# A change to a kernel

A Trainium2 kernel in raw Bass. Each change is traced through the code before it is run; then its result is given, and at the end why.

## The inputs

From the reference program:

~~~python
D_MODEL = 1024
BATCH = 1
SEQ = 256
DEPTH = 2
HEAD_DIM = 64
MOBA_HEADS = 4
MOBA_BLOCK = 256
MOBA_TOPK = 3
SWA_Q_HEADS = 4
SWA_KV_HEADS = 2
SWA_WINDOW = 128
DIFF_HEADS = 4
DIFF_V_DIM = 2 * HEAD_DIM
A_Q = MOBA_HEADS * HEAD_DIM
B_Q = SWA_Q_HEADS * HEAD_DIM
B_KV = SWA_KV_HEADS * HEAD_DIM
C_QK = DIFF_HEADS * 2 * HEAD_DIM
C_V = DIFF_HEADS * DIFF_V_DIM
N_BRANCH = 3
SPLIT_SIZES = (A_Q, A_Q, A_Q, B_Q, B_KV, B_KV, C_QK, C_QK, C_V, N_BRANCH * D_MODEL)
IN_COLS = A_Q * 3 + B_Q + 2 * B_KV + 2 * C_QK + C_V + N_BRANCH * D_MODEL
D_FF = 2816
FFN_HALF = 0.5
ROPE_THETA = 10000.0
Q_BLOCK = 128
EPS = 1e-6
NEG = -1e30
kernel_name = "hybrid_moba_swa_diff_macaron"
_drawn_inputs = setup_inputs
def setup_inputs(seed: int = 0) -> dict:
    key = jax.random.key(seed)
    ks = jax.random.split(key, 32)
    L, D, F, dh = DEPTH, D_MODEL, D_FF, HEAD_DIM
    def w(k, shape, fan_in):
        return jax.random.normal(k, shape, jnp.float32) * fan_in ** -0.5
    def gain(k, shape):
        return 1.0 + 0.02 * jax.random.normal(k, shape, jnp.float32)
    def small(k, shape, sc):
        return sc * jax.random.normal(k, shape, jnp.float32)
    return {
        "x": jax.random.normal(ks[0], (BATCH, SEQ, D), jnp.float32),
        "ffn1_norm": gain(ks[1], (L, D)),
        "ffn1_w_gate": w(ks[2], (L, D, F), D),
        "ffn1_w_up": w(ks[3], (L, D, F), D),
        "ffn1_w_down": w(ks[4], (L, F, D), F),
        "mix_norm": gain(ks[5], (L, D)),
        "w_in": w(ks[6], (L, D, IN_COLS), D),
        "moba_q_norm": gain(ks[7], (L, dh)),
        "moba_k_norm": gain(ks[8], (L, dh)),
        "swa_q_norm": gain(ks[9], (L, dh)),
        "swa_k_norm": gain(ks[10], (L, dh)),
        "swa_sinks": small(ks[11], (L, SWA_Q_HEADS), 0.5),
        "diff_q_norm": gain(ks[12], (L, dh)),
        "diff_k_norm": gain(ks[13], (L, dh)),
        "diff_lambda_q1": small(ks[14], (L, dh), 0.1),
        "diff_lambda_k1": small(ks[15], (L, dh), 0.1),
        "diff_lambda_q2": small(ks[16], (L, dh), 0.1),
        "diff_lambda_k2": small(ks[17], (L, dh), 0.1),
        "diff_subln": gain(ks[18], (L, DIFF_V_DIM)),
        "w_branch_a": w(ks[19], (L, A_Q, D), A_Q),
        "w_branch_b": w(ks[20], (L, B_Q, D), B_Q),
        "w_branch_c": w(ks[21], (L, C_V, D), C_V),
        "w_out": w(ks[22], (L, D, D), D),
        "ffn2_norm": gain(ks[23], (L, D)),
        "ffn2_w_gate": w(ks[24], (L, D, F), D),
        "ffn2_w_up": w(ks[25], (L, D, F), D),
        "ffn2_w_down": w(ks[26], (L, F, D), F),
    }
def setup_inputs(seed=0):
    import zlib
    import numpy as np
    out = dict(_drawn_inputs(seed))
    spreads = {}
    factors = {'ffn1_norm': 3.959,
     'moba_q_norm': 8.0,
     'moba_k_norm': 8.0,
     'swa_q_norm': 8.0,
     'swa_k_norm': 8.0,
     'swa_sinks': 200.0,
     'diff_q_norm': 5.961,
     'diff_k_norm': 5.378,
     'diff_subln': 14.348,
     'ffn2_norm': 5.393}
    for name, (base, spread) in spreads.items():
        noise = np.random.default_rng([zlib.crc32(name.encode()), seed]).standard_normal(out[name].shape)
        drawn = base * np.exp(spread * noise) if base else spread * noise
        out[name] = __import__('jax').numpy.asarray(drawn.astype(out[name].dtype))
    for name, factor in factors.items():
        out[name] = (out[name] * factor).astype(out[name].dtype)
    return out
~~~

## The kernel

This version passes the check below. Parts that the changes do not touch are left out, as marked.

~~~python
from contextlib import ExitStack
import numpy as np
import concourse.bass as bass
from concourse import mybir
F32 = mybir.dt.float32
F32R = mybir.dt.float32r
I32 = mybir.dt.int32
ALU = mybir.AluOpType
ACT = mybir.ActivationFunctionType
AXIS_X = mybir.AxisListType.X
P = 128
S = 256
HALVES = S // P
D = 1024
KB = D // P
# ... lines 16 to 18 left out
DH = 64
# ... lines 20 to 22 left out
SCALE = DH ** -0.5
LAM_INIT = [0.8 - 0.6 * float(np.exp(-0.3 * layer)) for layer in range(DEPTH)]
QA, KA, VA, QB, KBC, VB, QC, KC, VC, GATES = 0, 256, 512, 768, 1024, 1152, 1280, 1792, 2304, 2816
GATE_ORDER = (0, 1, 2, 4, 3, 5)
PROJ = [(QC, 512), (KC, 512), (VC, 512), (QA, 512), (VA, 512), (KBC, 256)] + [(GATES + 512 * g, 512) for g in GATE_ORDER]
RING = 6
# ... lines 29 to 41 left out
ROPE_GAIN, LAM_VEC, SINK = 0, 6 * DH, 10 * DH
# ... lines 43 to 45 left out
SLOTS = [16, 20, 24, 27, 30, 33, 36, 39, 42, 45]
# ... lines 47 to 52 left out
PER_LAYER = {
# ... lines 54 to 62 left out
    "probs_copied": 8, "context_done": 8, "context_read": 8, "context_high": 4, "subln_squares": 1, "subln_ready": 1,
    "lambda_sums": 1, "lambda_exps": 1,
}
CREDIT = {"pair_used": RING, "low_ready": 2 * RING}
def ring_slots(items, mix_first, mix_items):
    full_rounds = next(a for a in range(mix_items // RING, -1, -1)
                       if (mix_items - RING * a) % (RING - 1) == 0)
    short_rounds = (mix_items - RING * full_rounds) // (RING - 1)
    slots = [n % RING for n in range(mix_first)]
    first = mix_first % RING
    order = [(first + k) % RING for k in range(RING)]
    slots += order[:-1] * short_rounds + order * full_rounds
    slots += [(first + k) % RING for k in range(items - len(slots))]
    assert slots[-1] == RING - 1
# ... lines 77 to 82 left out
def build(nc, a):
    ctx = ExitStack()
    with ctx:
        def sb(name, shape, dt=F32):
            return ctx.enter_context(nc.sbuf_tensor(name, shape, dt))
        raw = sb("raw", [P, RING, 2048])
        w_high = sb("w_high", [P, RING, 1024], F32R)
        w_low = sb("w_low", [P, RING, 1024], F32R)
        x = sb("x", [P, HALVES, D])
        xT = sb("xT", [P, KB, 2, S], F32R)
        xT_high, xT_low = xT[:, :, 0], xT[:, :, 1]
        oT_high = sb("oT_high", [P, KB, S], F32R)
        oT_low = sb("oT_low", [P, KB, S], F32R)
        gates = sb("gates", [P, HALVES, 3 * D])
        values = sb("values", [P, HALVES, 896])
        o_nat = sb("o_nat", [P, HALVES, D])
        work = sb("work", [P, 2048])
        silu, hidden, gate_scaled, up_sum = (work[:, 512 * n:512 * n + 512].rearrange("p (f s) -> p f s", f=2) for n in range(4))
        norm_row = sb("norm_row", [P, S])
        qk_raw = [work[:, 1024 * b:1024 * b + 1024].rearrange("p (t c) -> p t c", t=HALVES) for b in range(2)]
        merged = work[:, :].rearrange("p (t c) -> p t c", t=HALVES)
        roped = o_nat[:, :, 0:512]
# ... lines 105 to 110 stand in the diff
        trig = sb("trig", [P, 2, HALVES, DH])
        gains_all = sb("gains_all", [P, DEPTH, GAINS])
        params = sb("params", [P, PARAMS])
        rope_cos, rope_sin = (gates[:, n, 4 * 512:4 * 512 + 12 * DH].rearrange("p (i t d) -> p i t d", i=6, t=HALVES) for n in range(2))
        gain_rows = probsT[:, 0, 0:P]
        small = sb("small", [P, 8, 16])
        head_scale = sb("head_scale", [P, HALVES, 30])
        norm_sq, norm_scale, neg_lam = (small[:, 1, n:n + 2] for n in (4, 6, 8))
        neg_half = small[:, 3, :]
        stats = sb("stats", [P, 6, 2, 4])
        row_max_of, neg_max_of, row_sum_of, inv_sum_of, sink_diff_of, sink_exp_of = (
            [stats[:, i, n] for n in range(2)] for i in range(6))
        banks = ctx.enter_context(nc.psum_tensor("bank", [P, 8, 512], F32))
        bank = [banks[:, b] for b in range(8)]
        sem = {name: ctx.enter_context(nc.semaphore(name)) for name in PER_LAYER}
        fill_landed = [ctx.enter_context(nc.semaphore(f"fill_landed{n}")) for n in range(RING)]
# ... lines 127 to 145 left out
        block = ctx.enter_context(nc.Block())
# ... lines 147 to 151 left out
        def qk_blocks(first, count):
            base, per_half, c0 = (0, 4, 0) if first < 8 else (8, 2, 1024) if first < 12 else (12, 2, 1536)
            half, n = divmod(first - base, per_half)
            return gates[:, half, c0 + n * S:c0 + (n + count) * S]
# ... lines 156 to 162 left out
        def quarter(half, cols):
            return bank[4 + half + 2 * cols]
        def gate(branch, n):
            half, cols = QUARTERS[n]
            c0 = branch * D + 512 * cols
            return gates[:, half, c0:c0 + 512]
# ... lines 169 to 171 left out
        def b_quarter(half, cols):
            return bank[half + 2 * cols]
# ... lines 174 to 176 left out
        def stage_tiles(stage):
            return (oT_high, oT_low) if stage == ST_O else (xT_high, xT_low)
        def banks_split(stage, group, n):
            return BANKS_BEFORE[stage] + 2 * group + n + 1
        def value(name, layer, k):
            return layer * PER_LAYER[name] + (k + CREDIT.get(name, 0))
        def first_pairs(layer, p):
            return [(layer, p + n) for n in range(4)]
        @block.sync
        def _(sp):
# ... lines 187 to 192 left out
            def rows(w, layer, k0, nk, c0, width):
                return w[bass.ds(layer, 1), k0 * P:(k0 + nk) * P, c0:c0 + width].rearrange("o (k p) c -> p (o k) c", p=P)
# ... lines 195 to 213 left out
            def local_heads(w, layer):
                def sources(slot):
                    v = slot.rearrange("p (k c) -> p k c", k=2)
                    for t in range(2):
                        yield v[t * DH:t * DH + DH], w[bass.ds(layer, 1), 2 * t * DH:2 * t * DH + 2 * DH, :].rearrange(
                            "o (k d) c -> d (o k) c", d=DH)
                return sources
            def proj(layer, c0, width, k0, nk):
                def sources(slot):
                    v = slot.rearrange("p (k c) -> p k c", k=nk)
                    for h in range(2):
                        yield v[:, h * nk // 2:(h + 1) * nk // 2], rows(a["w_in"], layer, k0 + h * nk // 2, nk // 2, c0, width)
# ... lines 226 to 249 left out
            for layer in range(DEPTH):
                ffn(layer, 0, a["ffn1_w_gate"], a["ffn1_w_up"], a["ffn1_w_down"])
                n = MIX0 // 2
                for c0, width in PROJ:
                    if width == 512:
                        fill(layer, n, proj(layer, c0, width, 0, 4))
                        fill(layer, n + 1, proj(layer, c0, width, 4, 4))
                        n += 2
                    else:
                        fill(layer, n, proj(layer, c0, width, 0, 8))
# ... lines 260 to 269 left out
            for n, (half, columns) in enumerate(pieces):
                sp.wait_ge(sem["residual_done"], value("residual_done", DEPTH, n - 3))
                sp.dma_start(a["out"][0, half * P:half * P + P, columns], x[:, half, columns]).then_inc(stored, 16)
            sp.wait_ge(stored, 16 * 5)
        PROJ_END = np.cumsum([width // 128 for _, width in PROJ]) - 1
        ROPE_CHUNKS = {0: 1, 1: 2, 3: 3, 4: 4}
        SQUARES_AT = {0: 9, 1: 13, 3: 21, 4: 28}
        ROPE_AT = {0: 10, 1: 14, 3: 23, 4: 31}
        SIGMOID_AT = {6: 46, 7: 47, 8: 48, 9: 49}
        SUBLN_AT = 39
        LAMBDA_AT = 15
        MERGE_A_AT, MERGE_B_AT, MERGE_C_AT, MERGED_AT = 52, 54, 55, (56, 60)
        ROPE_HEADS = {0: (0, 8, 0, [(0, 8, True)]), 1: (1, 8, 8, [(1, 8, False)]), 3: (0, 8, 16, [(2, 4, True), (3, 4, False)]),
                      4: (1, 6, 24, [(4, 4, True), (5, 2, False)])}
# ... lines 284 to 289 stand in the diff
            return u - 4
        @block.gpsimd
        def _(pool):
            pool.memset(zero[:, :].bitcast(F32), 0.0).then_inc(zero_ready, 1)
            pool.memset(ident[:, :], 0.0)
            pool.drain()
            pool.affine_select(out=ident[:, :], in_=ident[:, :], compare_op=ALU.not_equal, fill=1.0, base=0,
                               pattern=[[-1, P]], channel_multiplier=1).then_inc(ident_ready, 1)
            pool.memset(masks[:, :, :], 0.0)
            pool.memset(neg_half[:, :], -0.5)
            pool.drain()
            for n in (1, 3):
                pool.affine_select(out=masks[:, n], in_=masks[:, n], compare_op=ALU.is_ge, fill=NEG, base=0,
# ... lines 303 to 317 left out
            def scale_heads(layer, chunk):
# ... lines 319 to 323 left out
                c0 = 0
                for _, count, is_q in parts:
                    scale, eps = (1.0, EPS * DH) if is_q else (1.0 / DH, EPS)
                    pool.tensor_scalar(v[:, :, c0:c0 + count], total[:, :, c0:c0 + count], scale, eps, ALU.mult, ALU.add)
                    c0 += count
# ... lines 329 to 340 left out
            for layer in range(DEPTH):
# ... lines 342 to 344 left out
                for i, name in enumerate(("diff_q_norm", "diff_k_norm", "moba_q_norm", "moba_k_norm", "swa_q_norm", "swa_k_norm",
                                          "diff_lambda_q1", "diff_lambda_k1", "diff_lambda_q2", "diff_lambda_k2", "swa_sinks")):
                    n = DH * i
                    pool.dma_start(params[:, n:min(n + DH, PARAMS)], a[name][bass.ds(layer, 1)].to_broadcast([P, min(DH, PARAMS - n)])
# ... lines 349 to 353 left out
                shape = [P, 6, HALVES, DH]
                pool.tensor_tensor(rope_cos[:, :, :, :], g.unsqueeze(2).to_broadcast(shape),
                                   trig[:, 0].unsqueeze(1).to_broadcast(shape), ALU.mult)
                h = DH // 2
                for to, of in ((slice(0, h), slice(h, DH)), (slice(h, DH), slice(0, h))):
# ... lines 359 to 366 left out
        @block.tensor
        def _(pe):
# ... lines 369 to 376 left out
            def turn_group(layer, stage, group, source, parts=(0, 1)):
                blocks = group_blocks(stage, group)
                for n, kb in enumerate(blocks):
                    if n // 2 not in parts:
                        continue
                    for half in range(HALVES):
                        last = nc.tensor.transpose(
                            bank[GROUP_BANKS[stage][2 * group + n // 2]][:, (n % 2) * S + half * P:(n % 2) * S + half * P + P],
# ... lines 385 to 387 left out
            def inner_parts(slot, b0, full_last=True):
                def column(k, n):
                    return slice((k % 2) * 512 + n * P, (k % 2) * 512 + n * P + P)
                def full(k, n):
                    return nc.tensor.matmul(bank[b0 + n][:, :], w_high[:, slot, column(k, n)], xT[:, k], start=k == 0, stop=full_last and k == KB - 1)
                def high_part(k, n, weights=w_low, start=False):
                    return nc.tensor.matmul(bank[b0 + n][:, 0:S], weights[:, slot, column(k, n)], xT_high[:, k], start=start,
                                            stop=k == KB - 1 and not full_last)
                def low_part(k, n):
                    return nc.tensor.matmul(bank[b0 + n][:, S:2 * S], w_high[:, slot, column(k, n)], xT_low[:, k], start=False, stop=False)
# ... lines 398 to 451 left out
            def last_pairs(layer, p, high, low, kb, start, before_last=None, before=None, release=0, banks=quarter, count=2, halved=False):
                pe.wait_ge(sem["low_ready"], value("low_ready", layer, p + count))
                for n, (half, cols) in enumerate(QUARTERS):
# ... lines 455 to 458 left out
                    if n == 3 and halved:
                        for c0, target in ((0, banks(half, cols)[:, 0:S]), (S, bank[0][:, 0:S])):
                            for k in range(count):
                                last = three_passes(target, token(high, kb + k, half), token(low, kb + k, half), PAIR_SLOT[p + k],
                                                    slice(cols * 512 + c0, cols * 512 + c0 + S), c0 > 0 and k == 0, k == count - 1)
# ... lines 464 to 471 left out
            def turn_row(layer, n, to=0):
                pe.wait_ge(sem["norm_ready"], value("norm_ready", layer, n))
                for half in range(HALVES):
                    last = nc.tensor.transpose(bank[to][:, half * P:half * P + P], norm_scale[:, half:half + 1].to_broadcast([P, P]),
                                               ident[:, :])
                last.then_inc(sem["row_turned"], 1)
            def warm(count):
                for _ in range(count):
                    nc.tensor.matmul(bank[7][:, :].rearrange("p (a b) -> p a b", a=4), zero[:, :],
# ... lines 481 to 524 left out
            def cold_row():
# ... lines 526 to 528 left out
                nc.tensor.transpose(bank[5][:, 0:GAIN_ROWS], gain_rows[0:GAIN_ROWS, :], ident[0:GAIN_ROWS, 0:GAIN_ROWS]).then_inc(gains_turned, 1)
            def opening_proj_pair(layer):
                p, width = MIX0, PROJ[0][1]
                products = [(k, half, bank[half][:, 0:width], slice(k * width, (k + 1) * width)) for k in range(2) for half in range(HALVES)]
# ... lines 533 to 563 left out
            def ffn(layer, first, stage, turned, chunks_before, after, halved=False):
# ... lines 565 to 568 left out
                def chunk(i, j, opens):
# ... lines 570 to 582 left out
                    for n in range(2):
                        wide_pair(layer, p + 4 + n, oT_high, oT_low, 2 * j + n, opens and n == 0, i * 12, release=1 - n)
# ... lines 585 to 591 left out
                last_pairs(layer, first + FFN_PAIRS - 2, oT_high, oT_low, 0, False, after, halved=halved)
            def proj_pair(layer, chunk, j, release):
# ... lines 594 to 597 left out
                for n in range(per_pair):
                    k = j * per_pair + n
                    for half in range(HALVES):
                        last = three_passes(bank[2 * (chunk % 2) + half][:, 0:width], token(xT_high, k, half),
# ... lines 602 to 605 left out
            def rope_turn(layer, n):
# ... lines 607 to 609 left out
                    pe.wait_ge(sem["rope_copied"], value("rope_copied", layer, n))
                if n >= 2:
                    pe.wait_ge(sem["probs_copied"], value("probs_copied", layer, {2: 2, 3: 5}[n]))
                    pe.wait_ge(sem["context_read"], value("context_read", layer, {2: 1, 3: 4}[n]))
                for b in range(count):
                    for half in range(HALVES):
                        last = nc.tensor.transpose(bank[6 + b // 2][:, (b % 2) * S + half * P:(b % 2) * S + half * P + P],
                                                   roped[:, half, (b + (n == 3)) * P:(b + (n == 3) + 1) * P], ident[:, :])
                last.then_inc(sem["rope_turned"], 1)
            def scores(layer, u):
                kind, qb, kb = UNITS[u]
                pe.wait_ge(sem["rope_copied"], value("rope_copied", layer, {"C": 2, "A": 3, "B": 4}[kind]))
                if u > 0:
                    pe.wait_ge(sem["scores_masked"], value("scores_masked", layer, u))
                else:
                    pe.wait_ge(sem["residual_done"], value("residual_done", layer, 4))
                q32, k32 = qk_blocks(qb, 1), qk_blocks(kb, 1)
                for t in range(2):
                    rows = slice(DH * t, DH * t + DH)
                    nc.tensor.matmul(bank[4 + t][:, 0:P], q32[rows, 0:P], k32[rows, 0:P], start=True, stop=True)
                    last = nc.tensor.matmul(bank[4 + t][:, P:3 * P], q32[rows, P:S], k32[rows, :], start=True, stop=True)
# ... lines 631 to 636 stand in the diff
                    for b in range(3):
                        n = 3 * t + b
                        last = nc.tensor.transpose(bank[6 + n // 4][:, n % 4 * P:n % 4 * P + P], probs_of[u % 2][:, t, b * P:(b + 1) * P], ident[:, :])
                last.then_inc(sem["probs_turned"], 1)
# ... lines 641 to 650 stand in the diff
                    nc.tensor.matmul(out[:, 0:P], pT[:, 0:P], v[:, 0], start=True, stop=True)
                    nc.tensor.matmul(out[:, P:S], pT[:, P:2 * P], v[:, 0], start=True, stop=False)
                    last = nc.tensor.matmul(out[:, P:S], pT[:, 2 * P:3 * P], v[:, 1], start=False, stop=True)
                else:
# ... lines 655 to 661 stand in the diff
                chunk, j = 0, 0
                for m in range(PROJ_PAIRS):
                    if m == 1:
                        pe.wait_ge(sem["residual_done"], value("residual_done", layer, 4))
                        pe.wait_ge(sem["blocks_low"], value("blocks_low", layer, banks_split(ST_MIX, 0, 1)))
                        turn_group(layer, ST_MIX, 1, x)
                    if m == 0:
                        opening_proj_pair(layer)
                        j = 1
                        continue
                    if m == 1:
                        pe.wait_ge(sem["blocks_low"], value("blocks_low", layer, banks_split(ST_MIX, 0, 1)))
                    if m in (2, 3):
                        pe.wait_ge(sem["blocks_low"], value("blocks_low", layer, banks_split(ST_MIX, 1, m - 2)))
                    if m in SLOTS[2:6]:
# ... lines 677 to 684 stand in the diff
                        if m == pos:
                            rope_turn(layer, n)
                    if m == O_TURN:
                        pe.wait_ge(sem["subln_ready"], value("subln_ready", layer, 1))
                        pe.wait_ge(sem["scores_masked"], value("scores_masked", layer, 8))
                        turn_group(layer, ST_O, 0, o_nat)
                    if j == 0 and chunk >= 2:
                        pe.wait_ge(sem["proj_read"], value("proj_read", layer, chunk - 1))
                    if j == 0 and chunk == 1:
                        pe.wait_ge(sem["blocks_low"], value("blocks_low", layer, banks_split(ST_MIX, 1, 1)))
                    proj_pair(layer, chunk, j, release=0 if j else 1)
                    j += 1
                    if j == PROJ[chunk][1] // 128:
                        chunk, j = chunk + 1, 0
            def branches(layer):
                p = BRANCH0
                pe.wait_ge(sem["context_read"], value("context_read", layer, 6))
                def heads_quarter_free(n):
# ... lines 703 to 710 stand in the diff
                last_pairs(layer, p + 2, oT_high, oT_low, 2, True, release=2, banks=b_quarter)
                def quarter_free(n):
                    pe.wait_ge(sem["merged"], value("merged", layer, n + 1))
                def turn_merged():
                    pe.wait_ge(sem["merged"], value("merged", layer, 6))
                    turn_group(layer, ST_MERGED, 0, merged)
                last_pairs(layer, p + 4, oT_high, oT_low, 4, True, turn_merged, quarter_free, release=2, count=4)
                p = OUT0
                def c_merged(n):
                    pe.wait_ge(sem["merged"], value("merged", layer, 5 + n))
                for k in range(KB - 2):
                    if k % 2 == 0:
                        pe.wait_ge(sem["blocks_low"], value("blocks_low", layer, banks_split(ST_MERGED, k // 4, k % 4 // 2)))
# ... lines 724 to 737 left out
            nc.tensor.transpose(bank[3][:, 0:16], gain_rows[0:16, :], ident[0:16, 0:16]).then_inc(first_gains_turned, 1)
# ... lines 739 to 751 left out
        @block.scalar
        def _(act):
            def high(layer, p, p_reg=None, fills=0):
# ... lines 755 to 762 left out
                if layer == 0 and p == 0:
                    act.activation(w_high[:, slot, 0:512], raw[:, in_slot, 0:512], ACT.Copy).then_inc(half_high, 1)
                    act.activation(w_high[:, slot, 512:1024], raw[:, in_slot, 512:1024], ACT.Copy).then_inc(sem["high_ready"], 1)
                    return
                act.activation(w_high[:, slot], raw[:, in_slot, (p % 2) * 1024:(p % 2) * 1024 + 1024], ACT.Copy
                               ).then_inc(sem["high_ready"], 1)
            def blocks_high(layer, stage, group, gain, parts=(0, 1)):
                tile = stage_tiles(stage)[0]
                blocks = group_blocks(stage, group)
                for b in parts:
                    source = bank[GROUP_BANKS[stage][2 * group + b]]
                    act.wait_ge(sem["blocks_turned"], value("blocks_turned", layer, banks_split(stage, group, b)))
                    if gain is None:
                        last = act.activation(tile[:, blocks[2 * b]:blocks[2 * b] + 2, :],
                                              source[:, :].rearrange("p (k s) -> p k s", k=2), ACT.Copy)
                    elif gain == G_SUBLN:
                        last = act.activation(tile[:, blocks[2 * b]:blocks[2 * b] + 2, :],
                                              source[:, :].rearrange("p (k s) -> p k s", k=2), ACT.Copy,
                                              scale=gains_all[:, layer, gain:gain + 1])
                    else:
                        for n in range(2):
                            kb = blocks[2 * b + n]
                            last = act.activation(tile[:, kb, :], source[:, n * S:(n + 1) * S], ACT.Copy,
# ... lines 786 to 813 left out
            def cold_rest_gains():
                act.wait_ge(gains_turned, 1)
                for i, g in ((1, G_MIX), (2, G_FFN2)):
                    act.activation(gains_all[:, :, g:g + KB], bank[5][:, 16 * i:16 * i + 16].rearrange("p (l k) -> p l k", l=DEPTH), ACT.Copy)
                for l in range(DEPTH):
                    act.activation(gains_all[:, l, G_SUBLN:G_SUBLN + 1], bank[5][:, 48 + l:49 + l], ACT.Copy, scale=1.0 - LAM_INIT[l])
# ... lines 820 to 832 left out
            def copy_row(layer, n):
                act.wait_ge(sem["row_turned"], value("row_turned", layer, n))
                act.activation(norm_row[:, :], bank[4 if layer == 0 and n == 1 else 0][:, 0:S], ACT.Copy).then_inc(sem["row_ready"], 1)
            def copy_rest(layer, chunk):
                b0 = inner_bank(chunk)
                act.wait_ge(sem["gate_done"], value("gate_done", layer, chunk))
                act.activation(gate_scaled[:, :, :], banks[:, b0:b0 + 2, S:2 * S], ACT.Copy).then_inc(sem["rest_copied"], 1)
                act.wait_ge(sem["gate_up_done"], value("gate_up_done", layer, chunk))
                act.activation(up_sum[:, :, :], banks[:, b0 + 2:b0 + 4, S:2 * S], ACT.Copy).then_inc(sem["rest_copied"], 1)
# ... lines 842 to 844 left out
            def hidden_high(layer, chunk, buf):
                act.wait_ge(sem["hidden_ready"], value("hidden_ready", layer, chunk))
                act.activation(hT(oT_high, buf), hidden[:, :, :], ACT.Copy).then_inc(sem["hidden_high"], 1)
# ... lines 848 to 880 left out
            def read_proj(layer, chunk):
# ... lines 882 to 887 left out
                for half in range(HALVES):
                    source, scale = bank[2 * (chunk % 2) + half], norm_scale[:, half:half + 1]
                    if chunk >= 6:
                        c0 = 512 * GATE_ORDER[chunk - 6]
                        last = act.activation(gates[:, half, c0:c0 + 512], source[:, :],
                                              ACT.Copy if chunk in SIGMOID_AT else ACT.Sigmoid, scale=scale)
                        continue
                    parts = {0: [(qk_raw[0], 0, 0, 512)], 1: [(qk_raw[1], 0, 0, 512)], 2: [(values, 384, 0, 512)],
                             3: [(qk_raw[0], 0, 0, 512)], 4: [(values, 0, 0, 256), (qk_raw[1], 0, 256, 256)],
                             5: [(qk_raw[1], 256, 0, 128), (values, 256, 128, 128)]}[chunk]
                    for tile, to, c0, width in parts:
                        last = act.activation(tile[:, half, to:to + width], source[:, c0:c0 + width], ACT.Copy, scale=scale)
                last.then_inc(sem["proj_read"], 1)
            def head_squares(layer, chunk):
# ... lines 902 to 905 left out
                act.activation(scratch[:, :, 0:heads * DH], qk_raw[buf][:, :, 0:heads * DH], ACT.Square
                               ).then_inc(sem["head_squares"], 1)
            def copy_rope(layer, n):
                first, count, _ = ROPE_TURNS[n]
                act.wait_ge(sem["rope_turned"], value("rope_turned", layer, n + 1))
                for b in range(0, count, 2):
                    w = min(2, count - b)
                    last = act.activation(qk_blocks(first + b, w), bank[6 + b // 2][:, 0:w * S], ACT.Copy)
                last.then_inc(sem["rope_copied"], 1)
            def exps(layer, u):
                probs, neg_max, row_sum = probs_of[u % 2], neg_max_of[u % 2], row_sum_of[u % 2]
                act.wait_ge(sem["scores_masked"], value("scores_masked", layer, u + 1))
                for t in range(2):
                    for half, cols in ((0, slice(0, P)), (1, slice(P, 3 * P))):
                        n = 2 * t + half
                        last = act.activation(probs[:, t, cols], probs[:, t, cols], ACT.Exp, bias=neg_max[:, n:n + 1],
                                              accum_out=row_sum[:, n:n + 1])
                if UNITS[u][0] == "B":
                    last = act.activation(sink_exp_of[u % 2][:, :], sink_diff_of[u % 2][:, :], ACT.Exp)
# ... lines 925 to 931 stand in the diff
            def read_context(layer, u):
                act.wait_ge(sem["context_done"], value("context_done", layer, u + 1))
                if u + 1 < 8 and UNITS[u + 1][0] != "C":
                    act.wait_ge(sem["probs_turned"], value("probs_turned", layer, u + 2))
                if UNITS[u][0] == "C":
                    c0 = context_column(u)
                    for half in range(HALVES):
                        last = act.activation(o_nat[:, half, c0:c0 + P], bank[7][:, S + half * P:S + half * P + P], ACT.Copy,
# ... lines 940 to 946 stand in the diff
                    for chunk, end in enumerate(PROJ_END):
                        if m == end + RING:
                            read_proj(layer, chunk)
# ... lines 950 to 957 stand in the diff
                        exps(layer, SLOTS.index(m - RING))
                    for n, (_, _, pos) in enumerate(ROPE_TURNS):
                        if m == pos + RING - 1:
                            copy_rope(layer, n)
                    for chunk, at in SQUARES_AT.items():
                        if m == at:
                            head_squares(layer, chunk)
                    if m == SUBLN_AT:
                        act.drain()
                        act.wait_ge(sem["rope_done"], value("rope_done", layer, 4))
                        act.activation(scratch[:, :, :], o_nat[:, :, 512:1024], ACT.Square).then_inc(sem["subln_squares"], 1)
                    if m == O_TURN + RING - 1:
                        blocks_high(layer, ST_O, 0, G_SUBLN)
                    for chunk, at in SIGMOID_AT.items():
                        if m == at:
                            c0 = 512 * GATE_ORDER[chunk - 6]
                            v = gates[:, :, c0:c0 + 512]
# ... lines 975 to 985 left out
            act.activation(gains_all[:, :, G_FFN1:G_FFN1 + KB], bank[3][:, 0:16].rearrange("p (l k) -> p l k", l=DEPTH), ACT.Copy)
# ... lines 987 to 998 left out
        @block.vector
        def _(dve):
            def low(layer, p, p_reg=None):
# ... lines 1002 to 1004 left out
                dve.tensor_tensor(w_low[:, slot], raw[:, FILL_SLOT[p // 2], (p % 2) * 1024:(p % 2) * 1024 + 1024],
                                  w_high[:, slot].bitcast(F32), ALU.subtract).then_inc(sem["low_ready"], 1)
            def blocks_low(layer, stage, group, gain, parts=(0, 1)):
                high_tile, low_tile = stage_tiles(stage)
                blocks = group_blocks(stage, group)
                for b in parts:
                    source = bank[GROUP_BANKS[stage][2 * group + b]]
                    dve.wait_ge(sem["blocks_high"], value("blocks_high", layer, banks_split(stage, group, b)))
                    if gain is None or gain == G_SUBLN:
                        kb = blocks[2 * b]
                        last = dve.scalar_tensor_tensor(
                            low_tile[:, kb:kb + 2, :], source[:, :].rearrange("p (k s) -> p k s", k=2),
                            1.0 if gain is None else gains_all[:, layer, gain:gain + 1], high_tile[:, kb:kb + 2, :].bitcast(F32),
                            ALU.mult, ALU.subtract)
                    else:
                        for n in range(2):
                            kb = blocks[2 * b + n]
                            last = dve.scalar_tensor_tensor(
                                low_tile[:, kb, :], source[:, n * S:(n + 1) * S], gains_all[:, layer, gain + kb:gain + kb + 1],
                                high_tile[:, kb, :].bitcast(F32), ALU.mult, ALU.subtract)
# ... lines 1025 to 1031 left out
            def sum_gate(layer, chunk):
                dve.wait_ge(sem["rest_copied"], value("rest_copied", layer, 2 * chunk - 1))
                b0 = inner_bank(chunk)
                dve.tensor_tensor(gate_scaled[:, :, :], banks[:, b0:b0 + 2, 0:S], gate_scaled[:, :, :], ALU.add).then_inc(sem["gate_summed"], 1)
            def scale_gate(layer, chunk):
                sum_gate(layer, chunk)
                dve.drain()
                dve.tensor_tensor(gate_scaled[:, :, :], gate_scaled[:, :, :], norm_row[:, :].unsqueeze(1).to_broadcast([P, 2, S]), ALU.mult
                                  ).then_inc(sem["gate_scaled"], 1)
            def sum_up(layer, chunk):
                dve.wait_ge(sem["rest_copied"], value("rest_copied", layer, 2 * chunk))
                b0 = inner_bank(chunk)
                dve.tensor_tensor(up_sum[:, :, :], banks[:, b0 + 2:b0 + 4, 0:S], up_sum[:, :, :], ALU.add).then_inc(sem["up_summed"], 1)
            def cold_first_chunk():
# ... lines 1046 to 1053 left out
                dve.tensor_tensor(gate_scaled[:, :, :], gate_scaled[:, :, :], norm_row[:, :].unsqueeze(1).to_broadcast([P, 2, S]), ALU.mult
# ... lines 1055 to 1068 left out
            def hidden_low(layer, chunk, buf):
                dve.wait_ge(sem["hidden_high"], value("hidden_high", layer, chunk))
                dve.tensor_tensor(hT(oT_low, buf), hidden[:, :, :], hT(oT_high, buf).bitcast(F32), ALU.subtract
# ... lines 1072 to 1107 left out
            def lambda_exponents(layer):
# ... lines 1109 to 1111 left out
                for n in range(2):
                    dve.tensor_tensor_reduce(out=scratch[:, 0, 0:DH], in0=vec[:, 2 * n], in1=vec[:, 2 * n + 1], scale=1.0, scalar=0.0,
# ... lines 1114 to 1116 left out
            def total_heads(layer, chunk):
# ... lines 1118 to 1120 left out
                dve.tensor_reduce(total.rearrange("p (t h) -> p t h", t=HALVES),
                                  scratch[:, :, 0:heads * DH].rearrange("p t (h d) -> p t h d", d=DH), axis=AXIS_X, op=ALU.add
                                  ).then_inc(sem["head_totals"], 1)
            def rope(layer, chunk, feed):
                buf, heads, scale0, parts = ROPE_HEADS[chunk]
                n = ROPE_CHUNKS[chunk] - 1
                h = DH // 2
# ... lines 1128 to 1130 left out
                c0 = 0
                for table, count, _ in parts:
                    v = qk_raw[buf][:, :, c0 * DH:(c0 + count) * DH].rearrange("p t (h d) -> p t h d", d=DH)
                    w = scratch[:, :, c0 * DH:(c0 + count) * DH].rearrange("p t (h d) -> p t h d", d=DH)
                    for to, of in ((slice(0, h), slice(h, DH)), (slice(h, DH), slice(0, h))):
# ... lines 1136 to 1138 left out
                    dve.tensor_tensor(v, v, rope_cos[:, table].unsqueeze(2).to_broadcast([P, HALVES, count, DH]), ALU.mult)
                    c0 += count
# ... lines 1141 to 1145 left out
                if chunk == 4:
                    for half in range(HALVES):
                        out = roped[:, half, P:P + 4 * DH].rearrange("p (b a d) -> p a b d", b=2, a=2)
                        v, w = (t[:, half, 0:4 * DH].rearrange("p (a b d) -> p a b d", a=2, b=2) for t in (qk_raw[buf], scratch))
                        dve.tensor_tensor(out, v, w, ALU.add)
                    last = dve.tensor_tensor(roped[:, :, P + 4 * DH:P + 6 * DH], qk_raw[buf][:, :, 4 * DH:6 * DH],
                                             scratch[:, :, 4 * DH:6 * DH], ALU.add)
                else:
                    last = dve.tensor_tensor(roped[:, :, 0:heads * DH], qk_raw[buf][:, :, 0:heads * DH],
                                             scratch[:, :, 0:heads * DH], ALU.add)
                c0 = 0
                for _, count, is_q in parts:
                    if not is_q:
                        dve.drain()
                        dve.wait_ge(sem["heads_scaled"], value("heads_scaled", layer, ROPE_CHUNKS[chunk]))
                        k = roped[:, :, out0 + c0 * DH:out0 + (c0 + count) * DH].rearrange("p t (h d) -> p t h d", d=DH)
                        r = head_scale[:, :, scale0 + c0:scale0 + c0 + count]
                        last = dve.tensor_tensor(k, k, r.unsqueeze(3).to_broadcast([P, HALVES, count, DH]), ALU.mult)
                    c0 += count
                last.then_inc(sem["rope_done"], 1)
            def mask_scores(layer, u):
# ... lines 1167 to 1170 left out
                    dve.wait_ge(sem["probs_turned"], value("probs_turned", layer, u - 1))
                dve.sem_inc(dve_waited, 1)
                for t in range(2):
                    for half, cols in ((0, slice(0, P)), (1, slice(P, 3 * P))):
                        mask = masks[:, 1] if half == 0 else masks[:, 2:4] if kind == "B" else masks[:, 0:2]
                        out, source = probs[:, t, cols], bank[4 + t][:, cols]
# ... lines 1177 to 1181 left out
                if kind == "B":
# ... lines 1183 to 1187 left out
                    for t in range(2):
                        n = SINK + (u - 6) + 2 * t
                        dve.tensor_scalar(sink_diff[:, 2 * t:2 * t + 2], row_max[:, 2 * t:2 * t + 2], params[:, n:n + 1], -1.0,
                                          ALU.subtract, ALU.mult)
                dve.tensor_scalar(neg_max[:, :], row_max[:, :], -1.0, None, ALU.mult).then_inc(sem["scores_masked"], 1)
            def normalise(layer, u):
                kind = UNITS[u][0]
                probs, row_sum, inv_sum, sink_exp, ratio = (v[u % 2] for v in (probs_of, row_sum_of, inv_sum_of, sink_exp_of, sink_diff_of))
                if u == 0:
                    dve.wait_ge(sem["lambda_exps"], value("lambda_exps", layer, 1))
                    dve.tensor_tensor(neg_lam[:, 1:2], small[:, 1, 1:2], gains_all[:, layer, LAM_INIT_AT:LAM_INIT_AT + 1], ALU.subtract)
                    dve.drain()
                    dve.tensor_tensor(neg_lam[:, 0:1], neg_lam[:, 1:2], small[:, 1, 0:1], ALU.subtract)
# ... lines 1201 to 1206 left out
                if kind == "C":
                    dve.scalar_tensor_tensor(ratio[:, 0:2], inv_sum[:, 2:4], neg_lam[:, 0:1], row_sum[:, 0:2], ALU.mult, ALU.mult)
                    dve.drain()
                    for half, cols in ((0, slice(0, P)), (1, slice(P, 3 * P))):
                        last = dve.scalar_tensor_tensor(probs[:, 0, cols], probs[:, 1, cols], ratio[:, half:half + 1],
                                                        probs[:, 0, cols], ALU.mult, ALU.add)
                else:
                    for t in range(2):
                        for half, cols in ((0, slice(0, P)), (1, slice(P, 3 * P))):
                            last = dve.tensor_scalar(probs[:, t, cols], probs[:, t, cols], inv_sum[:, 2 * t + half:2 * t + half + 1], None, ALU.mult)
                last.then_inc(sem["probs_ready"], 1)
            def context_low(layer, u):
                block = context_block(u)
# ... lines 1220 to 1226 stand in the diff
                total = small[:, 4, 0:HALVES * 4]
                dve.tensor_reduce(total.rearrange("p (t h) -> p t h", t=HALVES),
                                  scratch[:, :, :].rearrange("p t (h d) -> p t h d", d=P), axis=AXIS_X, op=ALU.add
                                  ).then_inc(sem["head_totals"], 1)
            def subln(layer):
                v = o_nat[:, :, 512:1024].rearrange("p t (h d) -> p t h d", d=P)
                r = small[:, 7, 0:HALVES * 4].rearrange("p (t h) -> p t h", t=HALVES).unsqueeze(3).to_broadcast([P, HALVES, 4, P])
                dve.wait_ge(sem["heads_scaled"], value("heads_scaled", layer, 5))
                dve.tensor_tensor(v, v, r, ALU.mult).then_inc(sem["subln_ready"], 1)
            def merge_a(layer, n):
                dve.wait_ge(sem["product_done"], value("product_done", layer, 4 + n + 1))
                dve.tensor_tensor(merged_quarter(n), quarter(*QUARTERS[n])[:, :], gate(0, n), ALU.mult
                                  ).then_inc(sem["merged"], 1)
# ... lines 1240 to 1249 left out
            def mixing(layer):
# ... lines 1251 to 1257 left out
                for m in range(4, FFN2_0 - MIX0 + 4):
                    if m - RING in SLOTS[:8]:
                        normalise(layer, SLOTS.index(m - RING))
                    if m - (RING - 1) in SLOTS[:8]:
                        mask_scores(layer, SLOTS.index(m - (RING - 1)))
                    for chunk, at in ROPE_AT.items():
                        if m == at:
                            total_heads(layer, chunk)
                            feed()
                            rope(layer, chunk, feed)
                    if m == SUBLN_AT + 1:
                        total_context(layer)
                    if m == SUBLN_AT + 2:
# ... lines 1271 to 1278 stand in the diff
                            merge_a(layer, n)
                    if m == MERGE_B_AT:
                        for n in range(4):
                            merge_b(layer, n)
                        for n in range(2):
                            merge_c(layer, n)
                    if m == MERGE_C_AT:
                        merge_c(layer, 2)
                        blocks_low(layer, ST_MERGED, 0, None)
                        merge_c(layer, 3)
                    if m == MERGED_AT[1]:
                        blocks_low(layer, ST_MERGED, 1, None)
                    if due == m:
# ... lines 1292 to 1314 left out
            dve.scalar_tensor_tensor(v, bank[0][:, 0:S], norm_scale[:, 1:2], v, ALU.mult, ALU.add).then_inc(sem["residual_done"], 1)
# ... lines 1316 to 1319 left out
def rotary_constants():
    inv_freq = np.float32(10000.0) ** (-np.arange(0, DH, 2, dtype=np.float32) / np.float32(DH))
    angle = np.arange(S, dtype=np.float32)[:, None] * inv_freq[None, :]
    cos, sin = np.cos(angle), np.sin(angle)
    table = np.stack([np.concatenate([cos, cos], 1), np.concatenate([-sin, sin], 1)])
    return np.ascontiguousarray(table.reshape(2, HALVES, P, DH).transpose(2, 0, 1, 3).astype(np.float32))
def kernel(**inputs):
# ... lines 1327 to 1333 left out
    tensors["out"] = nc.dram_tensor("out", (1, S, D), F32, kind="ExternalOutput").ap()
# ... lines 1335 to 1337 left out
~~~

## The check

Each version is built for the chip and then run in the instruction-level simulator with its race detector on. The run must end, and the outputs must be finite and agree with the reference within bounds. A version can fail by a data race, a semaphore race, a deadlock, NaN or inf, wrong values, a read of memory that it has not written, or a refusal by the build. The simulator fills memory that was never written with NaN and refuses most reads of bytes that still belong to an earlier tile.

## Change 1, to the kernel above

~~~diff
--- before.py
+++ after.py
@@ -105,6 +105,7 @@
         scratch = sb("scratch", [P, HALVES, 512])
         probs_of = [sb(f"probs{n}", [P, 2, 384]) for n in range(2)]
         probsT = sb("probsT", [P, 2, 384])
+        probsT_last = sb("probsT_last", [P, 2, 384])
         ident = sb("ident", [P, P])
         masks = sb("masks", [P, 4, P])
         zero = sb("zero", [P, P], F32R)
@@ -284,6 +285,10 @@
         def query_scale(u, t, half):
             h = {"C": 2 * u + t, "A": 16 + 2 * (u - 4) + t, "B": 24 + (u - 6) + 2 * t}[UNITS[u][0]]
             return head_scale[:, half, h:h + 1]
+        def turned_probs(u):
+            return probsT_last if u == 7 else probsT
+        def context_out(u):
+            return bank[6][:, 0:S] if u == 7 else bank[7][:, S:2 * S]
         def context_column(u):
             return 512 + P * u
         def context_block(u):
@@ -631,6 +636,9 @@
                 last.then_inc(sem["scores_done"], 1)
             def turn_probs(layer, u):
                 kind = UNITS[u][0]
+                if u == 7:
+                    pe.wait_ge(sem["probs_copied"], value("probs_copied", layer, 7))
+                    pe.wait_ge(sem["context_read"], value("context_read", layer, 6))
                 pe.wait_ge(sem["probs_ready"], value("probs_ready", layer, u + 1))
                 pe.wait_ge(sem["rope_copied"], value("rope_copied", layer, sum(pos < SLOTS[u + 1] for _, _, pos in ROPE_TURNS)))
                 for t in range(1 if kind == "C" else 2):
@@ -641,10 +649,10 @@
             def context(layer, u):
                 kind = UNITS[u][0]
                 pe.wait_ge(sem["probs_copied"], value("probs_copied", layer, u + 1))
-                if u > 0:
+                if 0 < u < 7:
                     pe.wait_ge(sem["context_read"], value("context_read", layer, u))
                 pe.wait_ge(sem["rope_copied"], value("rope_copied", layer, sum(pos < SLOTS[u + 2] for _, _, pos in ROPE_TURNS)))
-                out = bank[7][:, S:2 * S]
+                out = context_out(u)
                 if kind == "C":
                     c0 = 384 + u * P
                     pT, v = probsT[:, 0], values[:, :, c0:c0 + P]
@@ -655,7 +663,7 @@
                     for half, queries, keys in ((0, slice(0, S), slice(0, S)), (1, slice(P, S), slice(S, S + P))):
                         for t in range(2):
                             c0 = (2 * (u - 4) + t) * DH if kind == "A" else 256 + t * DH
-                            last = nc.tensor.matmul(out[t * DH:t * DH + DH, queries], values[:, half, c0:c0 + DH], probsT[:, t, keys],
+                            last = nc.tensor.matmul(out[t * DH:t * DH + DH, queries], values[:, half, c0:c0 + DH], turned_probs(u)[:, t, keys],
                                                     start=half == 0, stop=half == 1)
                 last.then_inc(sem["context_done"], 1)
             def mixing(layer):
@@ -677,8 +685,11 @@
                         context(layer, SLOTS.index(m) - 2)
                     if m in SLOTS[:8]:
                         scores(layer, SLOTS.index(m))
-                    if m in SLOTS[6:]:
+                    if m in SLOTS[6:8]:
                         context(layer, SLOTS.index(m) - 2)
+                    if m == SLOTS[9]:
+                        context(layer, 6)
+                        context(layer, 7)
                     if m in SLOTS[1:9]:
                         turn_probs(layer, SLOTS.index(m) - 1)
                     for n, (_, _, pos) in enumerate(ROPE_TURNS):
@@ -703,8 +714,6 @@
                     if n == 0:
                         pe.wait_ge(sem["blocks_low"], value("blocks_low", layer, banks_split(ST_O, 0, 1)))
                     if n == 2:
-                        pe.wait_ge(sem["probs_copied"], value("probs_copied", layer, 8))
-                    if n == 3:
                         pe.wait_ge(sem["context_read"], value("context_read", layer, 8))
                 last_pairs(layer, p, oT_high, oT_low, 0, True, before=heads_quarter_free, release=1)
                 pe.wait_ge(sem["proj_read"], value("proj_read", layer, len(PROJ)))
@@ -925,7 +934,7 @@
                 last.then_inc(sem["exps_ready"], 1)
             def copy_probs(layer, u):
                 act.wait_ge(sem["probs_turned"], value("probs_turned", layer, u + 1))
-                flat = probsT[:, :, :].rearrange("p t k -> p (t k)")
+                flat = turned_probs(u)[:, :, :].rearrange("p t k -> p (t k)")
                 for first, b, width in ((0, 6, 3 * P),) if UNITS[u][0] == "C" else ((2 * S, 7, S), (0, 6, 2 * S)):
                     last = act.activation(flat[:, first:first + width], bank[b][:, 0:width], ACT.Copy)
                 last.then_inc(sem["probs_copied"], 1)
@@ -940,7 +949,7 @@
                                               scale=inv_sum_of[u % 2][:, half:half + 1])
                     last.then_inc(sem["context_read"], 1)
                 else:
-                    act.activation(oT_high[:, context_block(u), :], bank[7][:, S:2 * S], ACT.Copy).then_inc(sem["context_high"], 1)
+                    act.activation(oT_high[:, context_block(u), :], context_out(u), ACT.Copy).then_inc(sem["context_high"], 1)
             def mixing(layer):
                 norm_turned(layer, ST_MIX, G_MIX, 4)
                 for m in range(4, FFN2_0 - MIX0 + 4):
@@ -950,8 +959,11 @@
                     if m == LAMBDA_AT:
                         act.wait_ge(sem["lambda_sums"], value("lambda_sums", layer, 1))
                         act.activation(small[:, 1, 0:2], small[:, 0, 0:2], ACT.Exp).then_inc(sem["lambda_exps"], 1)
-                    if m - (RING - 1) in SLOTS[2:]:
+                    if m - (RING - 1) in SLOTS[2:8]:
                         read_context(layer, SLOTS.index(m - (RING - 1)) - 2)
+                    if m - (RING - 1) == SLOTS[9]:
+                        read_context(layer, 6)
+                        read_context(layer, 7)
                     if m - (RING - 1) in SLOTS[1:9]:
                         copy_probs(layer, SLOTS.index(m - (RING - 1)) - 1)
                     if m - RING in SLOTS[:8]:
@@ -1220,7 +1232,7 @@
                 dve.wait_ge(sem["context_high"], value("context_high", layer, u - 3))
                 if u + 1 < 8:
                     dve.wait_ge(sem["probs_copied"], value("probs_copied", layer, u + 2))
-                dve.tensor_tensor(oT_low[:, block, :], bank[7][:, S:2 * S], oT_high[:, block, :].bitcast(F32), ALU.subtract
+                dve.tensor_tensor(oT_low[:, block, :], context_out(u), oT_high[:, block, :].bitcast(F32), ALU.subtract
                                   ).then_inc(sem["context_read"], 1)
             def total_context(layer):
                 dve.wait_ge(sem["subln_squares"], value("subln_squares", layer, 1))
@@ -1271,8 +1283,11 @@
                         subln(layer)
                     if m == O_TURN + RING - 1:
                         blocks_low(layer, ST_O, 0, G_SUBLN)
-                    if m - (RING - 1) in SLOTS[6:]:
+                    if m - (RING - 1) in SLOTS[6:8]:
                         context_low(layer, SLOTS.index(m - (RING - 1)) - 2)
+                    if m - (RING - 1) == SLOTS[9]:
+                        context_low(layer, 6)
+                        context_low(layer, 7)
                     if m == MERGE_A_AT:
                         dve.wait_ge(sem["proj_read"], value("proj_read", layer, len(PROJ)))
                         for n in range(4):
~~~

### Trace

1. Hunks in order.
- A new SBUF tile `probsT_last` of [P, 2, 384] F32 is added, 3072 bytes per partition.
- `turned_probs(u)` picks that tile for u=7. `context_out(u)` is bank 6 [0:256] for u=7, else bank 7 [256:512].
- PE `turn_probs(7)` first waits `probs_copied` 7 and `context_read` 6.
- PE `context(u)` skips its `context_read` wait for u=7 and writes `context_out(u)`.
- The A/B matmuls read `turned_probs(u)`.
- PE `context(6)` moves from m=42 to m=45, directly before `context(7)`.
- `heads_quarter_free` waits `context_read` 8 at n=2. Its `probs_copied` 8 and n=3 waits are gone.
- ACT `copy_probs` writes the chosen tile. `read_context(6)` moves from m=47 to m=50.
- DVE `context_low` reads `context_out(u)`. `context_low(6)` moves from m=47 to m=50.

2. Space. Large tiles: raw 49152, w_high and w_low 49152, x 8192, xT 16384, oT pair 16384, gates 24576, values 7168, o_nat 8192, work 8192, norm_row 1024, scratch 4096, probs 6144, probsT 3072, new 3072. These come to 204800. ident, masks, zero and trig add 4096, making 208896. params is 2576 if PARAMS is 644, gains about 208, small 512, head_scale 240, stats 192: about 212624. The Trainium skill's SBUF page leaves about 208 KiB (212992) usable. It fits, as far as the printed sizes show.

3. Operands. `context_out(7)` is [128, 256] F32, written by matmul at partitions 0 and 64 and read by ACT and DVE, like the old slice. `probsT_last` is SBUF, written by ACT and read as a moving operand. For unit 7 both column parts (0:512 and 512:768) are copied before `context(7)`, which waits `probs_copied` 8. The rows are therefore written before their first read.

4. First and middle trips. Units 0 to 3 keep their places in `SLOTS[2:6]`. Units 4 and 5 run at m=36 and 39, since `SLOTS[6:8]` is (36, 39). At m=39 PE issues `scores(7)`, `context(5)`, `turn_probs(6)`. ACT and DVE handle the unit 5 context at m=44. Nothing changes there.

5. Does PE deadlock at m=42 in `turn_probs(7)`? `probs_copied` 7 comes from `copy_probs(6)` at ACT m=44, which needs `probs_turned` 7 from PE m=39. `context_read` 6 comes from `context_low(5)` at DVE m=44, which needs `context_high` 2 and `probs_copied` 7. `probs_ready` 8 comes from `normalise(7)` at DVE m=45. By the six-pair ring, iteration 45 needs only pair 39. All of these precede m=42's products, so the waits are met. The exact feed lines are left out.

6. Is `probsT` safe for the late `context(6)`? It reads `probsT` at PE m=45, while `copy_probs(7)` at ACT m=47 now writes `probsT_last`. The line `return probsT_last if u == 7 else probsT` separates them.

7. PSUM bytes of the transposed probabilities. For kind B, `bank[6 + n // 4]` with n=0..5 fills all of bank 6 and bank 7 [0:256]. `turn_probs(7)` therefore writes bank 7 at m=42 while no context result is live there, since `context_read` 6 was waited. `copy_probs(7)` then reads bank 7 [0:256] and bank 6 [0:512], starting after `probs_turned` 8, and increments `probs_copied` to 8.

8. What orders that ACT read of bank 7 against `context(6)`? At PE m=45 the call evaluates `pe.wait_ge(sem["probs_copied"], value("probs_copied", layer, u + 1))` with u=6, so 7. That is the increment of `copy_probs(6)`, already met at m=42. `context_read` 6 is also met. The `rope_copied` wait counts turns with pos < 42, none of which follows `copy_probs(7)`. The wait for 8 belongs to `context(7)`, behind `context(6)`. So `context(6)` may write bank 7 [256:512] while ACT reads bank 7 [0:256].

9. Can another wait in between close this? PE m=42..44 run `proj_pair` for chunk 11. `PROJ_END` is 3, 7, 11, 15, 19, 21, 25, 29, 33, 37, 41, 45. The wait at m=42 is `proj_read` 10, which is chunk 9, read at ACT m=43. Pairs 42 to 44 are cast around ACT iterations 42 to 44, three or more before the `copy_probs(7)` of iteration 47. The O_TURN waits are `subln_ready` and `scores_masked` 8; DVE runs subln at about m=41, and it masks unit 7 at m=44. None follows `copy_probs(7)`. PE can reach m=45 with ACT still at the start of iteration 47, where `read_proj` of chunk 10 runs before the copy.

10. Do disjoint columns excuse it? The skill's PSUM page says a TensorE write and a ScalarE read in one bank and the same 32-partition quadrants collide whatever the columns, with an error and wrong read data. Both accesses cover all 128 partitions of bank 7. The kernel guards such pairs elsewhere: `read_context` waits `probs_turned` u+2 although the turn writes other columns, and `context_low` waits `probs_copied` u+2 although both engines only read. Before the change, `context(6)` preceded `turn_probs(7)` in PE order, and `copy_probs(7)` waited for that turn; matmuls complete in program order. The move removed exactly this order.

11. Remaining places. `context(7)` writes bank 6 after `probs_copied` 8, so the full bank 6 read is over. `read_context(6)` reads bank 7 while PE writes bank 6, and `context_low(6)` reads bank 7 after `context_high` 3 while ACT may read bank 6: different banks. In `heads_quarter_free`, `context_read` 8 implies that `context(7)`, and hence `copy_probs(7)`, is finished, so the dropped waits are covered at quarters 2 and 3.

12. Weighing. Values, space and waits for progress hold. The one fault is the unordered pair in bank 7: the write of `context(6)` at m=45 against the read of `copy_probs(7)`. Whether they overlap depends on timing, but no printed wait orders them, in either layer. The data would often still come out right because the columns differ, so the forecast is a report of a PSUM bank conflict rather than wrong values.

Verdict before the run: it fails with a data race (chance of passing: 19 in 100).

### Result

The version failed with a data race.

~~~text
PsumBankConflict: PSUM bank conflict (core 0): PE WRITE(bank) and the earlier Activation READ(bank) both use PSUM bank 7, partitions 0-31, and nothing orders them: the earlier instruction is Activation instruction #286 and engine PE is only synchronized with Activation instructions through #280.
Prior Instruction I-8311 : ACT Activation wait:S[probs_turned]>=8 out=[dt.float32@probsT_last_set+512:[[768, 128], [1, 256]]] in=[dt.float32@bank_set+3584:[[4096, 128], [1, 256]], 0, 1, 0] func=ActivationFunctionType.Copy 
Current Instruction I-2910 :  PE Matmult wait:S[rope_copied]>=4 out=[dt.float32@bank_set+3840:[[4096, 64], [1, 256]]] in=[dt.float32@probsT_set:[[768, 128], [1, 256]], dt.float32@values_set+256:[[1792, 128], [1, 64]]] start_tensor_calc=True stop_tensor_calc=False tile_size=(128, 64) tile_position=(0, 0) 
~~~

## Trying a fix

Step 8 found this. PE #I-2910, waiting `rope_copied` 4 and writing bank 7 from byte 3840, is `context(6)`; Activation #286 (I-8311), reading from byte 3584, is `copy_probs(7)`; PE is ordered only through #280. The repair makes `context(6)` wait for `probs_copied` 8.

~~~diff
--- before.py
+++ after.py
@@ -649,5 +649,5 @@
             def context(layer, u):
                 kind = UNITS[u][0]
-                pe.wait_ge(sem["probs_copied"], value("probs_copied", layer, u + 1))
+                pe.wait_ge(sem["probs_copied"], value("probs_copied", layer, 8 if u == 6 else u + 1))
                 if 0 < u < 7:
                     pe.wait_ge(sem["context_read"], value("context_read", layer, u))
~~~

The eighth `probs_copied` increment follows both reads of `copy_probs(7)`, so the bank 7 write comes after them. `context(7)` waits for the same count in the same pair, and `copy_probs(7)` needs only the turn of m=42, so no new cycle appears. The remaining risk is a fault hidden in left-out lines, or in unit 6 and unit 7 results now being pending together; their banks differ and their increments keep engine order. Chance of passing: 88 in 100.

The patched version passed the check.

The run confirms that waiting for `probs_copied` 8 orders the pair; on a chip the patched version was not run. The patch cures the fault and gives up the overlap of `context(6)` with `copy_probs(7)`. "From byte 3840" and "from byte 3584" are wrong: these are float32 element offsets. "Needs only the turn of m=42" leaves out the earlier ScalarE work queued before the copy.

## Why change 1 failed

The deciding rule is in the Trainium skill's PSUM page: two engines need an order between accesses to one bank and quadrant, whatever the columns. Before the change, `context(6)` stood before `turn_probs(7)` in PE order, and `copy_probs(7)` waited for that turn. On a chip an actual overlap raises `PSUM_COLLISION` and mostly corrupts the colliding read; whether timing brings one was not run.

The trace in hindsight. The trace's forecast of a data race was right. Step 8 decided it, and step 9's search for another wait is borne out, since the message finds no order for the pair. Step 12's "in either layer" is settled by the message only for layer 0, since the reported read waits `probs_turned` 8.

Step 12 is false in "The data would often still come out right because the columns differ": the Trainium skill's PSUM page has disjoint columns collide too, and overlapping reads mostly return wrong data.

Step 5's "iteration 45 needs only pair 39" and step 9's "cast around ACT iterations 42 to 44" rest on left-out lines. Step 2's total of 212624 takes `PARAMS` and the gains size as assumed; the build accepted the space. The patched version passed, so the check found no second fault behind the first.

To carry over. When a PE write is moved past a transpose that shares its PSUM bank and a quadrant, check that some wait at or before the write orders it after the ScalarE or VectorE read of that transpose, even if the columns are disjoint and the SBUF target has been split off.
